# A change to a kernel

A Trainium2 kernel in raw Bass. Each change is traced through the code before it is run; then its result is given, and at the end why.

## The inputs

From the reference program:

~~~python
D_MODEL = 1024
BATCH = 1
SEQ = 512
DEPTH = 4
N_MIXERS = 3
EXPAND = 2
D_INNER = EXPAND * D_MODEL
POOL_WINDOWS = (2, 4, 8, 16)
N_POOL_GROUPS = len(POOL_WINDOWS)
POOL_GROUP = D_INNER // N_POOL_GROUPS
CONV_WIDTH = 3
N_HEADS = 16
QK_NOPE_DIM = 128
QK_ROPE_DIM = 64
V_HEAD_DIM = D_INNER // N_HEADS
Q_LORA_RANK = 384
KV_LORA_RANK = 256
MLA_IN_DIM = Q_LORA_RANK + KV_LORA_RANK + QK_ROPE_DIM + D_INNER
ATTN_SCALE = (QK_NOPE_DIM + QK_ROPE_DIM) ** -0.5
ROPE_BASE = 10000.0
Q_BLOCK = 128
NORM_EPS = 1e-6
MAX_POS_OFFSET = 1024
N_POOL = (DEPTH + 2) // 3
N_CONV = (DEPTH + 1) // 3
N_MLA = DEPTH // 3
DEPTH_2 = 1
HEAD_DIM = 64
SWA_HEADS = 4
SWA_KV_HEADS = 2
SWA_WINDOW = 128
SWA_BLOCK = 128
MOBA_HEADS = 4
MOBA_BLOCK = 256
MOBA_TOPK = 3
MOBA_QCHUNK = 64
DN_HEADS = 4
DN_HEAD_DIM = 128
DN_CONV = 4
DN_CHUNK = 64
D_FF = 2816
FFN_CONV = 3
NEG_INF = -1e30
SWA_Q = SWA_HEADS * HEAD_DIM
SWA_KV = SWA_KV_HEADS * HEAD_DIM
MOBA_W = MOBA_HEADS * HEAD_DIM
def setup_inputs(seed=0):
    out = dict(first_inputs(seed))
    for name, value in second_inputs(seed + 1).items():
        if name != "x":
            out[name + "_2"] = value
    return out
def setup_inputs(seed=0):
    import zlib
    import numpy as np
    out = dict(_drawn_inputs(seed))
    spreads = {}
    factors = {'mla_norm': 8.0,
     'mla_q_norm': 8.0,
     'mla_kv_norm': 8.0,
     'swa_sinks_2': 64.0,
     'ffn_conv_b_2': 3.436}
    for name, (base, spread) in spreads.items():
        noise = np.random.default_rng([zlib.crc32(name.encode()), seed]).standard_normal(out[name].shape)
        drawn = base * np.exp(spread * noise) if base else spread * noise
        out[name] = __import__('jax').numpy.asarray(drawn.astype(out[name].dtype))
    for name, factor in factors.items():
        out[name] = (out[name] * factor).astype(out[name].dtype)
    return out
~~~

## The kernel

This version passes the check below. Parts that the changes do not touch are left out, as marked.

~~~python
import concourse.bass as bass
import concourse.mybir as mybir
from contextlib import ExitStack
F32 = mybir.dt.float32
F32R = mybir.dt.float32r
I32 = mybir.dt.int32
ALU = mybir.AluOpType
ACT = mybir.ActivationFunctionType
AX = mybir.AxisListType
P = 128
S = 512
D = 1024
DI = 2048
DT = D // P
# ... lines 15 to 20 left out
SCALE = (128 + 64) ** -0.5
# ... lines 22 to 28 left out
CHUNK = 64
# ... lines 30 to 33 left out
BANKS = 4
# ... lines 35 to 37 left out
for _name, _n in (("pool_norm0", DT), ("pool_norm1", DT), ("conv_norm", DT), ("mla_norm", DT), ("final_norm", DT),
                  ("mix_pre", DT), ("mix_post", DT), ("ffn_pre", DT), ("ffn_post", DT),
                  ("pool_scale0", IT), ("pool_scale1", IT), ("conv_w", CONV * IT), ("q_norm", 3), ("kv_norm", 2),
                  ("ffn_conv_w", CONV * 2 * FT), ("ffn_conv_b", 2 * FT), ("dn_conv", 4 * 12), ("dn_norm", 1),
# ... lines 42 to 45 left out
CONSTS = {}
_at = 0
for _name, _n in (("ident", P), ("swap", P), ("causal", P), ("poolfix", 4 * PAD), ("freq", 2), ("phase", 2),
                  ("eps", 1), ("eps2", 1)):
    CONSTS[_name] = _at
    _at += _n
NCONSTS = _at
# ... lines 53 to 69 left out
        for blk in range(4 if p == 0 else 2 if p < HEAD_PAIRS - 1 else 0):
# ... lines 71 to 92 left out
        self.made = 0
# ... lines 94 to 102 left out
HEADS = range(4)
CHUNKS = S // CHUNK
PAIRS = 2 * CHUNKS
EARLY_OUT = 3
SPARE_BANK = 0
def mixer_steps():
    def each(*names):
        return [(n, h) for h in HEADS for n in names]
    pe = each("ssk") + each("ssq") + ["rowt"] + each("bb") + each("bg") + each("vt") + each("kt") + each("g1") + each("g2")
    pe += each("x1") + each("bg2")
    dve = ["ydt", "beta", "g", "cols"] + each("kf") + ["cd"] + each("kb")
    dve += [("qf", 0), ("qf", 1)] + each("dt") + [("qf", 2), ("qf", 3)] + each("kbe") + each("lt", "xt0") + each("at")
    dve += each("e1") + each("qd")
    act = each("zs") + ["tanh", "e1", "nega", "ln"] + each("sk") + each("sq") + each("rk") + ["cexp"] + each("rq") + ["ckd"]
    act += each("edt") + each("vb") + each("kd") + each("xc") + each("egl", "eg")
    for l in range(1, LEVELS):
        pe += each(f"y{l}") + each(f"p{l}")
        dve += (each(f"e{l + 1}") if l < LEVELS - 1 else []) + each(f"xt{l}")
        act += each(f"yc{l}") + ([("fill", 2 * l - 2), ("fill", 2 * l - 1)] if l <= BIASES // 2 else [])
    pe += [("s", 0)] + each("wh") + each("wt") + each("u") + [("s", 1), ("av", 0), ("av", 1), ("o", 0), ("su", 0), ("av", 2), ("av", 3)]
    act += each("nw") + [("avc", 0), ("avc", 1), ("ex", 0), ("oc", 0), ("avc", 2), ("avc", 3), ("ex", 1)]
    dve += [("mx", 0)] + each("uc") + [("mx", 1), ("st", 0), ("rs", 0)]
# ... lines 125 to 127 left out
    def valued(k):
        if k >= 0:
            pe.append(("pv", k))
            act.append(("mc", k))
    for c in range(1, CHUNKS):
        a, b = 2 * c, 2 * c + 1
        pe += [("s", a), ("nv", c), ("s", b)]
        act += [("ex", a)]
        turned(a - 2)
        pe += [("o", c)] + ([("su", c)] if c < CHUNKS - 1 else [])
# ... lines 138 to 158 stand in the diff
        self.times, self.pers, self.loop = times, pers, eng.Fori(0, times)
    def __enter__(self):
        i = self.loop.__enter__()
        for c, per in self.pers.items():
            c.enter(i, per)
        return i
    def __exit__(self, *a):
        self.loop.__exit__(*a)
# ... lines 167 to 176 left out
def program(nc, x_in, stream, params_in, consts_in, consts2_in, pos_in, out, phases):
    ctx = ExitStack()
    with ctx:
        def sb(name, shape, dt=F32, on=ctx):
            return on.enter_context(nc.sbuf_tensor(name, shape, dt))
        def sem(name):
            return ctx.enter_context(nc.semaphore(name))
        params = sb("params_sb", [P, NPARAMS])
        consts = sb("consts_sb", [P, NCONSTS])
        ones = sb("ones", [P, P])
# ... lines 187 to 189 left out
        x = sb("x_res", [P, DT, S])
        late = ExitStack()
        x_mat = sb("x_mat", [P, 4, 4, CHUNK], F32, late)
        y_mat = sb("y_mat", [P, 4, 4, CHUNK], F32, late)
        e_mat = sb("e_mat", [P, 4, 4, CHUNK], F32, late)
        eg = sb("eg", [P, 4, 4, P], F32, late)
        sb("behind_eg", [P, 4, 4, CHUNK], F32, late)
        v_tok = sb("v_tok", [P, 4, 3, P], F32, late)
        late.close()
        late = ExitStack()
        probs = sb("probs", [P, 3, 2, S], F32, late)
        osq = sb("osq", [P, 2, 4, P], F32, late)
        probs_t = sb("probs_t", [P, 2, 2, S], F32, late)
        late.close()
        late = ExitStack()
        v_heads = sb("v_heads", [P, 2, 4, S], F32, late)
        pr = sb("pr", [P, 2, 2, S], F32, late)
        pt = sb("pt", [P, 2, 2, S], F32, late)
        late.close()
        xh = sb("xh", [P, DT, S], F32R)
        xl = sb("xl", [P, DT, S], F32R)
        w_stage = sb("w_stage", [P, RING, S])
        w_hi = sb("w_hi", [P, RING, S], F32R)
# ... lines 213 to 217 left out
        std = sb("std", [P, S])
# ... lines 219 to 245 left out
        over = ExitStack()
# ... lines 247 to 267 left out
        over = ExitStack()
        mixed = sb("mixed", [P, DT, S], F32, over)
        kb, decay = mixed[:, 0:4, :], mixed[:, 4:8, :]
# ... lines 271 to 273 left out
        raw = sb("raw", [P, S], F32, over)
# ... lines 275 to 278 left out
        cy = sb("cy", [P, 2, S], F32, over)
# ... lines 280 to 284 left out
        sb("behind_xt", [P, 4, 4, CHUNK], F32, over)
        squares_over = ExitStack()
        squares8 = sb("squares8", [P, 8, S], F32, squares_over)
        squares_over.close()
        vbeta = sb("vbeta", [P, 4, 4, P], F32, over)
        kdec = sb("kdec", [P, 4, 4, P], F32, over)
        state = sb("state", [P, 4, P], F32, over)
        vnew = sb("vnew", [P, S], F32, over)
# ... lines 293 to 303 stand in the diff
        nega = sb("nega", [P, 1], F32, over)
        less_sinks = sb("less_sinks", [P, 4], F32, over)
        over.close()
        proj = ctx.enter_context(nc.psum_tensor("proj", [P, BANKS, S], F32))
        aux = ctx.enter_context(nc.psum_tensor("aux", [P, 4, S], F32))
        loaded = [sem("loaded0"), sem("loaded1")]
        norm_loaded = sem("norm_loaded")
        consts_loaded = sem("consts_loaded")
# ... lines 312 to 360 left out
        gated = sem("gated")
        x_scaled = sem("x_scaled")
        mix_pe, mix_dve, mix_act = sem("mix_pe"), sem("mix_dve"), sem("mix_act")
        PE_STEP, DVE_STEP, ACT_STEP = (Steps(names) for names in mixer_steps())
        def banks(i):
            return proj[:, i, :] if i < BANKS else aux[:, i - BANKS, :]
        def blocks_of(ap):
            return ap.rearrange("p (b k) -> p b k", k=P)
        def level(l):
            return consts2[:, l * CHUNK:l * CHUNK + CHUNK].unsqueeze(1).broadcast_to([P, 4, CHUNK])
        def head_bank(h, i):
            return (aux if i == 0 else proj)[:, h, :]
# ... lines 373 to 376 left out
        def lower_of(h):
            return compact(kb[:, h, :])
        def within_of(h):
            return compact(kf[:, h, :])
        def pair_of(k):
            tl, qb = k // 4, k % 4
            first = max(qb - 1, 0) if tl < 2 else 0
# ... lines 384 to 391 stand in the diff
            return (tl, tl + 2) if tl < 2 else (2 * tl - 4, 2 * tl - 3)
        def bias_of(k, head):
            w = pair_of(k)[3]
            return bias_a[:, head, 2 * P - w:] if k < 8 else bias_b[:, head, 4 * P - w:]
        block = ctx.enter_context(nc.Block())
        def par(name, f):
            at = f + PARAMS[name]
            return params[:, bass.ds(at, 1)]
        def con(name, n=1, at=0):
            return consts[:, CONSTS[name] + at:CONSTS[name] + at + n]
# ... lines 402 to 405 left out
        def up_bank(j):
            return proj[:, 2 + j % 2, :]
# ... lines 408 to 421 left out
        def score_banks(qb, w):
            return aux[:, 2 * (qb % 2):2 * (qb % 2) + 2, 0:w]
# ... lines 424 to 426 left out
        MAXIMUM, BIAS, SUM, INVERSE = range(4)
# ... lines 428 to 456 left out
        def _(pool):
            pool.memset(ones[:, :], 1.0).then_inc(stage_free, RING)
# ... lines 459 to 491 left out
            for k in range(PAIRS - 1):
                w = pair_of(k)[3]
                pool.wait_ge(mix_dve, DVE_STEP["rs", k])
# ... lines 495 to 498 left out
                if k % 4 == 3 or k == PAIRS - 2:
                    blk = min(k // 4, 3)
                    pool.wait_ge(mix_act, ACT_STEP["osq", blk])
                    pool.tensor_tensor(mixed[:, 4:8, blk * P:blk * P + P], mixed[:, 4:8, blk * P:blk * P + P],
                                       zc[:, :, blk * P:blk * P + P], ALU.mult).then_inc(gated, 1)
            lo_units(n, units - n)
        @block.tensor
        def _(pe):
# ... lines 507 to 561 left out
            def stats():
                if two_sums[0]:
                    pe.wait_ge(both_done, 1)
                    pe.matmul(aux[:, 1, :], ones[:, :], ssum_gain[:, :], start=True, stop=True).then_inc(stat_done, 1)
                    squares.up(DT)
                pe.wait_ge(ssum_done, squares.up(DT))
                pe.matmul(aux[:, 0, :], ones[:, :], ssum[:, :], start=True, stop=True).then_inc(stat_done, 1)
            def latent_attention():
# ... lines 570 to 574 left out
                pe.matmul(aux[:, 0, :], ones[:, :], ssum[:, :], start=True, stop=True).then_inc(stat_done, 1)
                pe.wait_ge(norm_done, 2)
                pe.matmul(aux[:, 1, :], ones[:, :], sum_kv[:, :], start=True, stop=True).then_inc(stat_done, 1)
# ... lines 578 to 581 left out
                pe.matmul(aux[:, 2, :], con("swap", P), q_sin[:, :], start=True, stop=True).then_inc(extra_done, 1)
# ... lines 583 to 608 left out
                def swap_up():
                    j = next(ups)
                    up_free(pe, j)
                    pe.matmul(up_bank(j), con("swap", P), q_sin[:, :], start=True, stop=True).then_inc(up_done, 1)
                def v_up(blk, last):
# ... lines 614 to 616 left out
                    o, toks = up_bank(j), slice(blk * P, blk * P + P)
# ... lines 618 to 732 left out
            def made(ins, name):
                ins.then_inc(mix_pe, 1)
                PE_STEP.next(name)
# ... lines 736 to 762 left out
            def delta_products():
# ... lines 764 to 767 left out
                for h in HEADS:
                    pe.wait_ge(heads_in, 12 + 2 * (h + 1))
                    pe.wait_ge(mix_act, ACT_STEP["sk", h])
                    made(pe.matmul(head_bank(h, 0), ones[:, :], squares8[:, 4 + h, :], start=True, stop=True), ("ssq", h))
                tiles(1)
                pe.wait_ge(mix_dve, DVE_STEP["g"])
                pe.wait_ge(mix_act, ACT_STEP["sq", 3])
# ... lines 775 to 779 left out
                for h in HEADS:
                    if h == 0:
                        pe.wait_ge(mix_dve, DVE_STEP["cols"])
                    made(spread_row(h, 0, h), ("bb", h))
                tiles(1)
                for h in HEADS:
                    pe.wait_ge(mix_dve, DVE_STEP["kb", h])
# ... lines 787 to 794 left out
                for h in HEADS:
                    pe.wait_ge(mix_act, ACT_STEP["edt", h])
                    made(per_block(h, 0, None, lambda blk: vf[:, h, blk * P:blk * P + P], turn=True), ("vt", h))
                tiles(1)
                for h in HEADS:
                    pe.wait_ge(mix_act, ACT_STEP["vb", h])
                    made(per_block(h, 0, None, lambda blk: kf[:, h, blk * P:blk * P + P], turn=True), ("kt", h))
                tiles(1)
                for h in HEADS:
                    pe.wait_ge(mix_act, ACT_STEP["kd", h])
                    made(per_chunk(h, 0, tokens_of(kf, h), tokens_of(kb, h)), ("g1", h))
                tiles(1)
                for h in HEADS:
                    pe.wait_ge(mix_dve, DVE_STEP["lt", h])
                    made(per_chunk(h, 0, tokens_of(kf, h), tokens_of(qf, h)), ("g2", h))
                tiles(1)
            def inverse():
                for h in HEADS:
                    pe.wait_ge(mix_dve, DVE_STEP["at", h])
# ... lines 814 to 817 left out
                for l in range(1, LEVELS):
                    for h in HEADS:
                        if l == 1:
                            pe.wait_ge(mix_act, ACT_STEP["xc", h])
                            pe.wait_ge(mix_dve, DVE_STEP["qd", h])
                        else:
                            pe.wait_ge(mix_dve, DVE_STEP[f"xt{l - 1}", h])
                        made(per_chunk(h, 1, chunk_of(e_mat, h), chunk_of(x_mat, h)), (f"y{l}", h))
                    for h in HEADS:
                        pe.wait_ge(mix_act, ACT_STEP[f"yc{l}", h])
# ... lines 828 to 832 left out
                for half in range(2):
                    for first in (0, 2):
                        pair = ((first, CHUNK * half), (first + 1, CHUNK - CHUNK * half))
                        for h, r in pair:
                            if half:
                                pe.wait_ge(mix_pe, PE_STEP["wh", first + 1])
                            else:
                                pe.wait_ge(mix_dve, DVE_STEP[f"xt{LEVELS - 1}", h])
                        for blk in range(4):
                            for h, r in pair:
                                mm = pe.matmul(head_bank(h, 0)[:, blk * P + r:blk * P + r + CHUNK],
                                               blocks_of(vf[:, h, :])[r:r + CHUNK, blk, :], xt[r:r + CHUNK, h, blk, :],
# ... lines 845 to 847 left out
                for h in HEADS:
                    if h >= 2:
                        pe.wait_ge(mix_act, ACT_STEP["nw", h - 2])
# ... lines 851 to 855 left out
            def attend(k):
                _, qb, first, w = pair_of(k)
                tl = k // 4
                if k == 1:
                    pe.wait_ge(mix_dve, DVE_STEP["uc", 1])
                if k >= 2:
                    pe.wait_ge(mix_act, ACT_STEP["ex", k - 2])
                for t in range(2):
                    part = slice(64 * t, 64 * t + 64)
# ... lines 865 to 868 left out
            def new_values(c):
                r = CHUNK * (c % 2)
                toks = slice(c * CHUNK, c * CHUNK + CHUNK)
                pe.wait_ge(mix_dve, DVE_STEP["st", c - 1])
                for h in HEADS:
                    mm = pe.matmul(aux[r:r + CHUNK, 0, h * P:h * P + P], vf[:, h, toks], state[:, h, :],
                                   start=(h == 0), stop=True, skip_group_check=True)
                made(mm, ("nv", c))
            def output_and_update(c, last_value):
                blk, r = c // 2, CHUNK * (c % 2)
                toks = slice(c * CHUNK, c * CHUNK + CHUNK)
                if c:
                    pe.wait_ge(mix_act, ACT_STEP["oc", c - 1] if last_value < 0 else
                               max(ACT_STEP["oc", c - 1], ACT_STEP["mc", last_value]))
                    for h in HEADS:
                        pe.matmul(aux[:, 1, h * CHUNK:h * CHUNK + CHUNK], state[:, h, :], qf[:, h, toks],
                                  start=(h == 0), stop=False, skip_group_check=True)
                    pe.wait_ge(mix_dve, DVE_STEP["vn", c])
                else:
                    pe.wait_ge(mix_dve, DVE_STEP["uc", 3])
                def values_of(h):
                    return vnew[r:r + CHUNK, h * P:h * P + P] if c else vbeta[0:CHUNK, h, 0, :]
                for h in HEADS:
                    mm = pe.matmul(aux[:, 1, h * CHUNK:h * CHUNK + CHUNK], values_of(h), within_of(h)[r:r + CHUNK, blk, :],
                                   start=(c == 0 and h == 0), stop=True, skip_group_check=True)
                made(mm, ("o", c))
                if c < CHUNKS - 1:
                    for h in HEADS:
                        mm = pe.matmul(aux[:, 0, h * P:h * P + P], kdec[r:r + CHUNK, h, blk, :], values_of(h),
                                       start=(h == 0), stop=True, skip_group_check=True)
                    made(mm, ("su", c))
            def turn_values_in(blk):
                if blk < 2:
                    pe.wait_ge(mix_act, ACT_STEP["nw", 2 + blk])
                else:
                    pe.wait_ge(mix_act, ACT_STEP["avc", blk - 2])
                for i, v in enumerate((a_kv[:, 1, :], b_v[:, 0, :], b_v[:, 1, :])):
                    mm = pe.transpose(aux[:, 2 + blk % 2, i * P:i * P + P], v[:, blk * P:blk * P + P], con("ident", P))
                made(mm, ("av", blk))
            def turn(k):
                w = pair_of(k)[3]
                pe.wait_ge(mix_act, ACT_STEP["pc", k - 1] if k else ACT_STEP["avc", 3])
                if k < PAIRS - 1:
                    pe.wait_ge(pair_scaled, k + 1)
                else:
                    pe.wait_ge(mix_dve, DVE_STEP["scaled"])
                for t in range(2):
                    for kb_ in range(w // P):
                        mm = pe.transpose(aux[:, 2 + t, kb_ * P:kb_ * P + P],
                                          probs[:, k % 3, t, kb_ * P:kb_ * P + P], con("ident", P))
                made(mm, ("t", k))
            def values(k, outputs_read):
# ... lines 921 to 923 left out
                pe.wait_ge(mix_act, max(ACT_STEP["pc", k], ACT_STEP["oc", outputs_read]))
                if k:
                    pe.wait_ge(mix_act, ACT_STEP["mc", k - 1])
                for kb_ in range(w // P):
                    for t, head in enumerate(pair_heads(tl)):
                        at = 64 * t if tl < 2 else P + 64 * head
                        mm = pe.matmul(aux[64 * t:64 * t + 64, 1, 2 * P:3 * P],
                                       v_tok[:, first // P + kb_, at // P, at % P:at % P + 64],
# ... lines 932 to 946 stand in the diff
                inverse()
                attend(1)
                turn_values_in(0)
                turn_values_in(1)
                output_and_update(0, -1)
                turn_values_in(2)
                turn_values_in(3)
                for c in range(1, CHUNKS):
                    a, b = 2 * c, 2 * c + 1
                    attend(a)
                    new_values(c)
                    attend(b)
                    turn(a - 2)
# ... lines 960 to 1000 stand in the diff
                for t in range(TOGETHER):
                    b = k * TOGETHER + t
                    if b % 4 == 0:
                        pe.wait_ge(stage_free, unit.now(1 + RING))
                    o, slot, cols = proj[:, (tile.n + t) % BANKS, :], unit.n % RING, slice(b % 4 * P, b % 4 * P + P)
                    pe.matmul(o, w_hi[:, slot, cols], hi, start=(k == 0), stop=False)
                    pe.matmul(o, w_hi[:, slot, cols], lo, start=False, stop=False)
# ... lines 1008 to 1011 left out
            def together(tiles_of, first_wait, ks):
                pe.wait_ge(taken, tile.now(TOGETHER))
                for k in range(ks):
                    first_wait(k)
                    hi, lo = tiles_of(k)
                    for t in range(TOGETHER):
# ... lines 1018 to 1020 left out
                        o, slot, cols = proj[:, (tile.n + t) % BANKS, :], unit.n % RING, slice(b % 4 * P, b % 4 * P + P)
# ... lines 1022 to 1063 left out
        def _(act):
# ... lines 1065 to 1078 left out
            def square(of, gain=1.0):
                if sqs.n > 1:
                    act.wait_ge(ssum_done, sqs.now() - 1)
                act.activation(sq[:, sqs.n % 2, :], of, ACT.Square, scale=gain).then_inc(sq_done, 1)
                sqs.up()
            def residual_tile(f, gain, twice=False):
                square(x[:, f, :])
                if twice:
                    square(x[:, f, :], par("final_norm", f))
                if gain:
                    operand_hi(f, gain, twice)
            def operand_hi(f, gain, twice=False):
                act.activation(xh[:, f, :], x[:, f, :], ACT.Identity,
                               scale=gain_both[:, bass.ds(f, 1)] if twice else par(gain, f)).then_inc(xh_done, 1)
                hs.up()
            def deviation(ahead, twice=False):
                if ahead:
                    his(4)
                act.activation(warm[:, :], ones[:, 0:1], ACT.Ln)
                if twice:
                    stds.up()
                    act.wait_ge(stat_done, stds.n)
                    act.activation(std[:, :], aux[:, 1, :], ACT.Ln, bias=con("eps2"), scale=1.0 / D).then_inc(log_done, 1)
                    act.wait_ge(log_done, logs.up())
                    act.activation(rstd[:, :], std[:, :], ACT.Exp, scale=-0.5).then_inc(std_done, 1)
                    stds.up()
                    act.wait_ge(stat_done, stds.n)
                    act.activation(r_final[:, :], aux[:, 0, :], ACT.Ln, bias=con("eps"), scale=1.0 / D).then_inc(log_done, 1)
                    act.wait_ge(log_done, logs.up())
                    act.activation(r_final[:, :], r_final[:, :], ACT.Exp, scale=-0.5).then_inc(std_done, 1)
# ... lines 1109 to 1111 left out
                act.activation(std[:, :], aux[:, 0, :], ACT.Ln, bias=con("eps"), scale=1.0 / D).then_inc(log_done, 1)
                act.wait_ge(log_done, logs.up())
                act.activation(rstd[:, :], std[:, :], ACT.Exp, scale=-0.5).then_inc(std_done, 1)
# ... lines 1115 to 1146 left out
            def latent_attention():
# ... lines 1148 to 1154 left out
                for bank, n, to in ((0, 384, std), (1, 256, std_kv)):
                    stds.up()
                    act.wait_ge(stat_done, stds.n)
                    act.activation(to[:, :], aux[:, bank, :], ACT.Sqrt, bias=con("eps"), scale=1.0 / n).then_inc(std_done, 1)
                his(2)
                for f in range(5):
# ... lines 1161 to 1164 left out
                    act.activation(lat_h[:, f, :], lat[:, f, :], ACT.Identity, scale=gain_f).then_inc(lath_done, 1)
# ... lines 1166 to 1182 left out
                def expo(p, qb):
# ... lines 1184 to 1187 left out
                    for h in range(2):
                        e = act.activation(pr[:, qb % 2, h, 0:w], score_banks(qb, w)[:, h, :], ACT.Exp,
                                           bias=stat(BIAS, qb)[:, h:h + 1], scale=SCALE, accum_out=stat(SUM, qb)[:, h:h + 1])
# ... lines 1191 to 1233 left out
            def hybrid_mixer():
                act.dma_start(consts2[:, :], consts2_in).then_inc(consts2_loaded, 16)
                ins, convs = Count(), Count()
                def made(i, name):
                    i.then_inc(mix_act, 1)
                    act.wait_ge(mix_act, ACT_STEP.next(name))
                def conv_tile(to, square_to=None):
                    act.wait_ge(conv_done, convs.up())
                    act.activation(to, cy[:, (convs.n - 1) % 2, :], ACT.Silu).then_inc(heads_in, 1)
                    ins.up()
                    if square_to is not None:
                        act.wait_ge(heads_in, ins.now())
                        act.activation(square_to, to, ACT.Square).then_inc(heads_in, 1)
# ... lines 1247 to 1269 left out
                act.wait_ge(mix_dve, DVE_STEP["ydt"])
                made(act.activation(raw[0:4, :], raw[0:4, :], ACT.Tanh, scale=0.5), "tanh")
                his_of(1)
                made(act.activation(absy[32:36, :], absy[32:36, :], ACT.Exp, scale=-1.0), "e1")
                made(act.activation(nega[32:36, :], params[32:36, PARAMS["a_log"]:PARAMS["a_log"] + 1], ACT.Exp), "nega")
                made(act.activation(absy[32:36, :], absy[32:36, :], ACT.Ln, bias=ones[32:36, 0:1]), "ln")
                for h in HEADS:
                    act.wait_ge(mix_pe, PE_STEP["ssk", h])
                    made(act.activation(squares8[:, h, :], head_bank(h, 0), ACT.Ln, bias=con("eps")), ("sk", h))
                his_of(1)
                for h in HEADS:
                    act.wait_ge(mix_pe, PE_STEP["ssq", h])
                    made(act.activation(squares8[:, 4 + h, :], head_bank(h, 0), ACT.Ln, bias=con("eps")), ("sq", h))
                for h in HEADS:
                    made(act.activation(squares8[:, h, :], squares8[:, h, :], ACT.Exp, scale=-0.5), ("rk", h))
                his_of(1)
                act.wait_ge(mix_dve, DVE_STEP["cols"])
                made(act.activation(ceg[:, :, :], cols[:, :, 32:36], ACT.Exp), "cexp")
                for h in HEADS:
                    made(act.activation(squares8[:, 4 + h, :], squares8[:, 4 + h, :], ACT.Exp, scale=-0.5), ("rq", h))
                his_of(1)
                act.wait_ge(mix_dve, DVE_STEP["cd"])
                made(act.activation(ckd[:, :, :], ckd[:, :, :], ACT.Exp), "ckd")
                his_of(1)
                for h in HEADS:
                    act.wait_ge(mix_dve, DVE_STEP["dt", h])
                    made(act.activation(decay_of(h), decay_of(h), ACT.Exp), ("edt", h))
                his_of(1)
                for h in HEADS:
                    act.wait_ge(mix_pe, PE_STEP["vt", h])
                    for blk in range(4):
                        ins = act.activation(vbeta[:, h, blk, :], head_bank(h, 0)[:, blk * P:blk * P + P], ACT.Copy,
                                             scale=cols[:, blk, h:h + 1])
                    made(ins, ("vb", h))
                his_of(1)
                for h in HEADS:
                    act.wait_ge(mix_dve, DVE_STEP["kbe", h])
                    for blk in range(4):
                        ins = act.activation(kdec[:, h, blk, :], head_bank(h, 0)[:, blk * P:blk * P + P], ACT.Copy,
                                             scale=ckd[:, blk, h:h + 1])
                    made(ins, ("kd", h))
                his_of(3)
                for h in HEADS:
                    act.wait_ge(mix_pe, PE_STEP["x1", h])
                    made(act.activation(x_mat[:, h, :, :], compact(head_bank(h, 0)), ACT.Copy), ("xc", h))
                for h in HEADS:
                    act.wait_ge(mix_pe, PE_STEP["bg2", h])
                    made(act.activation(egl[:, h, :], head_bank(h, 1)[:, CHUNK - 1::CHUNK], ACT.Exp), ("egl", h))
                    made(act.activation(eg[:, h, :, :], blocks_of(head_bank(h, 1)), ACT.Exp), ("eg", h))
                for l in range(1, LEVELS):
                    for h in HEADS:
                        act.wait_ge(mix_pe, PE_STEP[f"y{l}", h])
                        made(act.activation(y_mat[:, h, :, :], compact(head_bank(h, 1)), ACT.Copy), (f"yc{l}", h))
                    if l == 1:
                        act.wait_ge(consts2_loaded, 16)
                        act.wait_ge(mix_dve, DVE_STEP["e1", 3])
                    for i in range(2 * l - 2, 2 * l) if l <= BIASES // 2 else ():
# ... lines 1327 to 1330 left out
                        made(act.activation(to, dist, ACT.Copy, scale=-slope), ("fill", i))
                for h in HEADS:
                    act.wait_ge(mix_pe, PE_STEP["wt", h])
                    made(act.activation(vf[:, h, :], head_bank(h, 0), ACT.Copy, scale=-1.0), ("nw", h))
                def values_in(blk):
                    act.wait_ge(mix_pe, PE_STEP["av", blk])
                    made(act.activation(v_tok[:, blk, :, :], blocks_of(aux[:, 2 + blk % 2, 0:3 * P]), ACT.Copy), ("avc", blk))
                def exponentials(k):
                    tl, w = k // 4, pair_of(k)[3]
                    act.wait_ge(mix_dve, DVE_STEP["mx", k])
                    if k >= 2:
                        act.wait_ge(pair_scaled, k - 1)
                    for t in range(2):
                        e = act.activation(probs[:, k % 3, t, 0:w], pair_scores(k)[:, t, :], ACT.Exp, scale=-1.0,
                                           bias=soft[:, k % 2, 0, t:t + 1], accum_out=soft[:, k % 2, 1, t:t + 1])
                    if tl < 2:
                        for t in range(2):
                            sink = PARAMS["sinks"] + 2 * tl + t
                            e = act.activation(soft[:, k % 2, 2, t:t + 1], params[:, sink:sink + 1], ACT.Exp,
                                               bias=soft[:, k % 2, 0, t:t + 1])
                    made(e, ("ex", k))
                def turned(k):
                    w = pair_of(k)[3]
                    act.wait_ge(mix_pe, PE_STEP["t", k])
                    made(act.activation(probs_t[:, k % 2, :, 0:w], aux[:, 2:4, 0:w], ACT.Copy), ("pc", k))
                def outputs_in(c):
                    act.wait_ge(mix_pe, PE_STEP["o", c])
                    made(act.activation(mixed[:, 4:8, c * CHUNK:c * CHUNK + CHUNK],
                                        aux[:, 1, 0:4 * CHUNK].rearrange("p (h k) -> p h k", k=CHUNK), ACT.Copy), ("oc", c))
                def valued(k):
# ... lines 1361 to 1363 left out
                    act.wait_ge(mix_pe, PE_STEP["pv", k])
                    made(act.activation(mixed[:, tl, qb * P:qb * P + P], aux[:, 1, 2 * P:3 * P], ACT.Copy), ("mc", k))
                    if qb == 3 and tl < 3:
                        hi_of_mixed(tl)
                def hi_of_mixed(k):
                    act.activation(act_h[:, k, :], mixed[:, k, :], ACT.Copy).then_inc(ah_done, 1)
# ... lines 1370 to 1373 left out
                values_in(2)
                values_in(3)
                exponentials(1)
                for c in range(1, CHUNKS):
                    a, b = 2 * c, 2 * c + 1
                    exponentials(a)
                    turned(a - 2)
# ... lines 1381 to 1400 stand in the diff
            act.dma_start(x[:, 1, :], x_in[:, 1, :]).then_inc(x_loaded[1], 16)
            act.dma_start(x[:, 2:4, :], x_in[:, 2:4, :]).then_inc(x_loaded[2], 16)
            act.wait_ge(stage_free, RING)
            act.activation(warm[:, :], ones[:, 0:1], ACT.Square)
            act.wait_ge(norm_loaded, 16)
            for f in range(DT):
                act.wait_ge(x_loaded[f if f < 2 else f // 2 + 1], 16)
# ... lines 1408 to 1410 left out
                if f == 4:
                    act.dma_start(params[:, DT:], params_in[:, DT:]).then_inc(consts_loaded, 16)
                    act.dma_start(consts[:, :], consts_in).then_inc(consts_loaded, 16)
# ... lines 1414 to 1419 left out
            for n, ph in enumerate(phases):
# ... lines 1421 to 1461 left out
                if ph == "ffn":
                    def gated(f, units=4):
# ... lines 1464 to 1469 left out
                    gated(0, 2)
                    gated(1, 2)
                    with Rolled(act, FT // 2 - 1, {unit: 8, tile: 4, gates: 2, silus: 2, prods: 2}) as i:
                        for t in range(2):
                            gated(i * 2 + (2 + t))
                    out_tiles_of_y(6)
        @block.vector
        def _(dve):
# ... lines 1478 to 1482 left out
            def bank(n_units):
                unit.up(n_units)
                dve.wait_ge(slot_free, unit.now() + RING)
                return proj[:, tile.n % BANKS, :]
# ... lines 1487 to 1499 left out
            def operand_lo(f, gain, twice=False):
                dve.wait_ge(xh_done, hs.up())
                dve.scalar_tensor_tensor(xl[:, f, :], x[:, f, :], gain_both[:, bass.ds(f, 1)] if twice else par(gain, f),
# ... lines 1503 to 1572 left out
            def latent_attention():
# ... lines 1574 to 1599 left out
                for t in range(IT):
# ... lines 1601 to 1608 left out
                    if t == 13:
                        dve.wait_ge(extra_done, 1)
                        dve.tensor_tensor(k_rot[:, :], k_rot[:, :], aux[:, 2, :], ALU.add).then_inc(k_rot_done, 1)
# ... lines 1612 to 1638 left out
                def normalise(p, qb):
# ... lines 1640 to 1643 left out
                    dve.reciprocal(stat(INVERSE, qb), stat(SUM, qb)).then_inc(sums_done, 1)
# ... lines 1645 to 1647 left out
                def gated_heads(p):
                    dve.wait_ge(pv_done, 4 * p + 4)
                    for h in range(2):
                        dve.tensor_tensor(og[:, h, :], proj[:, h, :], zs[:, 2 * p + h, :], ALU.mult).then_inc(og_done, 1)
# ... lines 1652 to 1695 left out
            def hybrid_mixer():
# ... lines 1697 to 1715 left out
                def made(ins, name):
                    ins.then_inc(mix_dve, 1)
                    dve.wait_ge(mix_dve, DVE_STEP.next(name))
# ... lines 1719 to 1732 left out
                def take_tile():
                    to, i, scale = next(rest_tiles)
                    take(dve.scalar_tensor_tensor(to[:, i, :], bank(2), scale, rstd[:, :], ALU.mult, ALU.mult))
                def normed(to, h, lengths, name, step):
                    dve.wait_ge(mix_act, ACT_STEP[step, h])
# ... lines 1738 to 1746 left out
                dve.wait_ge(mix_act, ACT_STEP["tanh"])
                made(dve.tensor_scalar(rows[0:4, :], raw[0:4, :], 0.5, 0.5, ALU.mult, ALU.add), "beta")
                dve.wait_ge(mix_act, ACT_STEP["ln"])
# ... lines 1750 to 1756 left out
                dve.wait_ge(mix_pe, PE_STEP["rowt"])
# ... lines 1758 to 1763 left out
                dve.wait_ge(mix_act, ACT_STEP["cexp"])
                link(dve.tensor_tensor(cbe[:, :, :], cols[:, :, 0:4], ceg[:, :, :], ALU.mult))
                made(dve.tensor_tensor(ckd[:, :, :], cols[:, :, 64:68], cols[:, :, 32:36], ALU.subtract), "cd")
                for h in HEADS:
                    dve.wait_ge(mix_pe, PE_STEP["bb", h])
# ... lines 1769 to 1773 left out
                mask_t = consts2[:, CONSTS2["mask_t"]:CONSTS2["mask_t"] + CHUNK].unsqueeze(1).broadcast_to([P, 4, CHUNK])
                ident_c = consts2[:, CONSTS2["ident_c"]:CONSTS2["ident_c"] + CHUNK].unsqueeze(1).broadcast_to([P, 4, CHUNK])
                for h in HEADS:
                    dve.wait_ge(mix_pe, PE_STEP["bg", h])
                    link(dve.tensor_tensor(decay_of(h), compact(head_bank(h, 0)),
                                           cols[:, :, 32 + h:33 + h].broadcast_to([P, 4, CHUNK]), ALU.subtract))
# ... lines 1780 to 1784 left out
                for h in HEADS:
                    dve.wait_ge(mix_pe, PE_STEP["kt", h])
# ... lines 1787 to 1791 left out
                for h in HEADS:
                    dve.wait_ge(mix_pe, PE_STEP["g1", h])
# ... lines 1794 to 1797 left out
                for h in HEADS:
                    dve.wait_ge(mix_pe, PE_STEP["g2", h])
# ... lines 1800 to 1803 left out
                for h in HEADS:
                    dve.wait_ge(mix_act, ACT_STEP["eg", h])
                    made(dve.tensor_tensor(blocks_of(qf[:, h, :]), blocks_of(qf[:, h, :]), eg[:, h, :, :], ALU.mult), ("qd", h))
                for l in range(1, LEVELS):
                    if l < LEVELS - 1:
                        for h in HEADS:
                            dve.wait_ge(mix_pe, PE_STEP[f"y{l}", h])
                            made(dve.tensor_tensor(e_mat[:, h, :, :], lower_of(h), level(l + 1), ALU.mult), (f"e{l + 1}", h))
                    for h in HEADS:
                        dve.wait_ge(mix_pe, PE_STEP[f"p{l}", h])
# ... lines 1814 to 1819 left out
                def scale_of(k):
                    sums = soft[:, k % 2, 1, :]
                    dve.wait_ge(mix_act, ACT_STEP["ex", k])
                    if k < 8:
                        link(dve.tensor_tensor(sums, sums, soft[:, k % 2, 2, :], ALU.add))
                    made(dve.reciprocal(sums, sums), ("rs", k))
                def maxima(k):
                    tl, w = k // 4, pair_of(k)[3]
                    dve.wait_ge(mix_pe, PE_STEP["s", k])
# ... lines 1829 to 1834 left out
                def lo_of_mixed(k):
                    als.up()
                    dve.wait_ge(ah_done, als.now())
                    dve.tensor_tensor(act_l[:, k, :], mixed[:, k, :], act_h[:, k, :].bitcast(F32),
                                      ALU.subtract).then_inc(al_done, 1)
                def scaled_x(f):
                    dve.scalar_tensor_tensor(x[:, f, :], x[:, f, :], par("final_norm", f), r_final[:, :],
                                             ALU.mult, ALU.mult).then_inc(x_scaled, 1)
                dve.wait_ge(mix_act, ACT_STEP["fill", BIASES - 1])
                def update_state(c):
                    dve.wait_ge(mix_pe, PE_STEP["su", c])
                    for h in HEADS:
                        if c:
                            ins = dve.scalar_tensor_tensor(state[:, h, :], state[:, h, :], egl[:, h, c:c + 1],
                                                           aux[:, 0, h * P:h * P + P], ALU.mult, ALU.add)
                        else:
                            ins = dve.tensor_copy(state[:, h, :], aux[:, 0, h * P:h * P + P])
                    made(ins, ("st", c))
                maxima(0)
                for h in HEADS:
                    dve.wait_ge(mix_pe, PE_STEP["u", h])
                    made(dve.tensor_copy(vbeta[:, h, :, :], blocks_of(update_bank(h))), ("uc", h))
# ... lines 1857 to 1860 left out
                for c in range(1, CHUNKS):
# ... lines 1862 to 1864 left out
                    dve.wait_ge(mix_pe, PE_STEP["nv", c])
                    made(dve.tensor_tensor(blocks_of(vnew[r:r + CHUNK, :]), blocks_of(aux[r:r + CHUNK, 0, :]),
                                           vbeta[r:r + CHUNK, :, c // 2, :], ALU.add), ("vn", c))
                    maxima(a)
                    maxima(b)
                    if c < CHUNKS - 1:
                        update_state(c)
                    scale_of(a)
                    scaled_x(c)
                    if c in (4, 6):
                        lo_of_mixed((c - 4) // 2)
                scale_of(PAIRS - 1)
                for t in range(2):
                    ins = dve.tensor_scalar(probs[:, (PAIRS - 1) % 3, t, :], probs[:, (PAIRS - 1) % 3, t, :],
# ... lines 1879 to 1896 stand in the diff
            dve.wait_ge(taken, BANKS)
            dve.wait_ge(slot_free, RING)
            dve.memset(rstd[:, :], 0.0).then_inc(ready, 1)
            dve.wait_ge(ready, 1)
            for f in range(DT):
                operand_lo(f, NORM_OF[phases[0]])
            for f in range(DT):
                add_square()
            deviation()
            for n, ph in enumerate(phases):
# ... lines 1907 to 1910 left out
                if ph.startswith("pool"):
                    link(dve.memset(upad[:, :, 0:PAD], 0.0))
                    for g, w in enumerate(WINDOWS):
                        for t in range(4):
# ... lines 1915 to 1918 left out
                            link(dve.tensor_tensor(wsum[:, 0:PAD], wsum[:, 0:PAD], con("poolfix", PAD, PAD * g),
# ... lines 1920 to 1924 left out
                    with Rolled(dve, 4, {unit: 12, tile: 8, silus: 4, als: 4}) as g:
                        for t in range(4):
                            take(dve.tensor_tensor(z4[:, t, :], bank(2), rstd[:, :], ALU.mult))
                        for t in range(4):
                            b = bank(1)
                            dve.wait_ge(silu_done, silus.up())
                            take(dve.scalar_tensor_tensor(prod[:, :], b, par("pool_scale" + ph[-1], g * 4 + t),
# ... lines 1932 to 1934 left out
                if ph == "conv":
                    link(dve.memset(qpad[:, 0:2], 0.0))
                    with Rolled(dve, IT, {unit: 8, tile: 4, silus: 1, als: 1, prods: 1, step: 5}) as f:
# ... lines 1938 to 1940 left out
                        link(dve.tensor_scalar(yb[:, :], qpad[:, 0:S], par("conv_w", f), None, ALU.mult))
                        for k in (1, 2):
                            link(dve.scalar_tensor_tensor(yb[:, :], qpad[:, k:k + S], par("conv_w", f + IT * k),
# ... lines 1944 to 1960 left out
                if ph == "ffn":
                    link(dve.memset(gpad[:, :, 0:2], 0.0))
                    def conv3(t, f):
                        take(dve.tensor_tensor(gpad[:, t, 2:2 + S], bank(2), rstd[:, :], ALU.mult))
                        link(dve.tensor_scalar(yg[:, t, :], gpad[:, t, 0:S], par("ffn_conv_w", f),
                                               par("ffn_conv_b", f), ALU.mult, ALU.add))
                        link(dve.scalar_tensor_tensor(yg[:, t, :], gpad[:, t, 1:1 + S], par("ffn_conv_w", f + 2 * FT),
                                                      yg[:, t, :], ALU.mult, ALU.add))
                        return dve.scalar_tensor_tensor(yg[:, t, :], gpad[:, t, 2:2 + S],
                                                        par("ffn_conv_w", f + 4 * FT), yg[:, t, :], ALU.mult, ALU.add)
# ... lines 1971 to 2080 left out
def pack(a, phases):
# ... lines 2082 to 2101 left out
    consts = np.zeros((P, NCONSTS), np.float32)
# ... lines 2103 to 2146 left out
~~~

## The check

Each version is built for the chip and then run in the instruction-level simulator with its race detector on. The run must end, and the outputs must be finite and agree with the reference within bounds. A version can fail by a data race, a semaphore race, a deadlock, NaN or inf, wrong values, a read of memory that it has not written, or a refusal by the build. The simulator fills memory that was never written with NaN and refuses most reads of bytes that still belong to an earlier tile.

## Change 1, to the kernel above

~~~diff
--- before.py
+++ after.py
@@ -138,21 +138,20 @@
         act += [("oc", c)] + ([("osq", c // 2)] if c % 2 else []) + [("ex", b)]
         valued(a - 3)
         turned(b - 2)
-        if c % 2 == 0:
-            pe += [("osum", c // 2 - 1)]
         valued(b - 3)
         dve += [("rs", a - 1), ("vn", c), ("mx", a), ("mx", b)] + ([("st", c)] if c < CHUNKS - 1 else []) + [("rs", a)]
-    pe += [("osum", CHUNKS // 2 - 1)]
-    act += ["osqrt"]
+    pe += [("ns", 0), ("ns", 1)]
+    act += [("nl", 0), ("nl", 1)]
     turned(PAIRS - 2)
+    pe += [("ns", 2)]
+    act += [("nl", 2)]
     valued(PAIRS - 3)
     turned(PAIRS - 1)
-    pe += ["ornt"]
+    pe += [("ns", 3)]
+    act += [("nl", 3)] + each("nr")
     valued(PAIRS - 2)
-    pe += [("ob", 0), ("ob", 1)]
     valued(PAIRS - 1)
-    pe += [("ob", 2), ("ob", 3)]
-    dve += [("rs", PAIRS - 1), "scaled", "orc", "orn"] + each("on")
+    dve += [("rs", PAIRS - 1), "scaled"] + each("on")
     return pe, dve, act
 class Rolled:
     def __init__(self, eng, times, pers):
@@ -293,11 +292,10 @@
         consts2 = sb("consts2_sb", [P, NCONSTS2], F32, over)
         cpad = sb("cpad", [P, 4 + S], F32, over)
         cols = sb("cols", [P, 4, 68], F32, over)
-        rc = sb("rc", [P, 16], F32, over)
         ceg = sb("ceg", [P, 4, 4], F32, over)
         cbe = sb("cbe", [P, 4, 4], F32, over)
         ckd = sb("ckd", [P, 4, 4], F32, over)
-        absy, rn = std, raw
+        absy = std
         bias_a = cy.rearrange("p a (h k) -> p (a h) k", k=2 * P)
         egl = sb("egl", [P, 4, 8], F32, over)
         soft = sb("soft", [P, 2, 3, 2], F32, over)
@@ -384,8 +382,10 @@
             return tl, qb, first * P, (qb + 1 - first) * P
         def pair_scores(k):
             return proj[:, 2 * (k % 2):2 * (k % 2) + 2, 0:pair_of(k)[3]]
-        def norm_bank(h):
-            return proj[:, SPARE_BANK, :] if h == 1 else aux[:, h, :]
+        def squares_of(blk):
+            return osq[:, blk, :, :] if blk < 2 else blocks_of(cy[:, blk - 2, :])
+        def norm_bank(blk):
+            return aux[:, 0, :] if blk % 2 else proj[:, SPARE_BANK, :]
         def update_bank(h):
             return proj[:, 2 + h, :] if h < 2 else aux[:, h - 2, :]
         def pair_heads(tl):
@@ -932,15 +932,9 @@
                                        probs_t[:, k % 2, t, kb_ * P:kb_ * P + P],
                                        start=(kb_ == 0), stop=(kb_ == w // P - 1), skip_group_check=True)
                 made(mm, ("pv", k))
-            def output_sums(n, last_value):
-                pe.wait_ge(mix_act, ACT_STEP["osq", n])
-                if last_value >= 0:
-                    pe.wait_ge(mix_act, ACT_STEP["mc", last_value])
-                for h in HEADS:
-                    col = 3 * P + 4 * n + h
-                    mm = pe.matmul(aux[:, 1, col:col + 1], osq[:, n % 2, h, :], ones[:, 0:1],
-                                   start=True, stop=True, skip_group_check=True)
-                made(mm, ("osum", n))
+            def output_sums(blk):
+                pe.wait_ge(mix_act, ACT_STEP["osq", blk] if blk < 2 else max(ACT_STEP["osq", blk], ACT_STEP["nl", blk - 2]))
+                made(pe.matmul(norm_bank(blk), ones[:, :], squares_of(blk), start=True, stop=True), ("ns", blk))
             def hybrid_mixer():
                 project_in(14)
                 delta_products()
@@ -960,41 +954,31 @@
                     output_and_update(c, a - 4)
                     values(a - 3, c)
                     turn(b - 2)
-                    if c % 2 == 0:
-                        output_sums(c // 2 - 1, a - 3)
                     values(b - 3, c)
-                output_sums(CHUNKS // 2 - 1, PAIRS - 4)
+                pe.wait_ge(mix_act, ACT_STEP["ex", PAIRS - 2])
+                pe.wait_ge(mix_dve, DVE_STEP["vn", CHUNKS - 1])
+                output_sums(0)
+                output_sums(1)
                 pe.wait_ge(mix_act, ACT_STEP["ex", PAIRS - 1])
                 assert (tile.n + TOGETHER) % BANKS == SPARE_BANK
                 pe.wait_ge(taken, tile.now(TOGETHER))
                 out_products(0)
                 turn(PAIRS - 2)
+                output_sums(2)
                 out_products(1)
-                pe.wait_ge(mix_act, ACT_STEP["osqrt"])
                 values(PAIRS - 3, CHUNKS - 1)
                 turn(PAIRS - 1)
-                pe.wait_ge(mix_dve, DVE_STEP["orc"])
-                for blk in range(4):
-                    mm = pe.transpose(aux[0:4, 0, blk * P:blk * P + P], rc[:, blk * 4:blk * 4 + 4], con("ident", P))
-                made(mm, "ornt")
+                output_sums(3)
                 out_products(2)
                 values(PAIRS - 2, CHUNKS - 1)
-                pe.wait_ge(mix_dve, DVE_STEP["orn"])
-                norm_rows(0)
-                norm_rows(1)
                 values(PAIRS - 1, CHUNKS - 1)
-                norm_rows(2)
-                norm_rows(3)
                 for k in range(EARLY_OUT, DT):
                     out_products(k)
                 tile.up(TOGETHER)
-                pe.wait_ge(mix_dve, DVE_STEP["on", 1])
+                pe.wait_ge(mix_act, ACT_STEP["nl", 2])
                 for t in range(DT - TOGETHER):
                     products(tile.n % BANKS, DT, of_mixed)
                 al.up(DT)
-            def norm_rows(h):
-                made(pe.matmul(norm_bank(h), consts[0:4, CONSTS["ident"] + h:CONSTS["ident"] + h + 1]
-                               .broadcast_to([4, P]), rn[0:4, :], start=True, stop=True), ("ob", h))
             def out_products(k):
                 pe.wait_ge(al_done, al.n + k + 1)
                 hi, lo = of_mixed(k)
@@ -1381,20 +1365,27 @@
                     outputs_in(c)
                     if c % 2:
                         toks = slice(c // 2 * P, c // 2 * P + P)
-                        made(act.activation(osq[:, c // 2 % 2, :, :], mixed[:, 4:8, toks], ACT.Square), ("osq", c // 2))
+                        made(act.activation(squares_of(c // 2), mixed[:, 4:8, toks], ACT.Square), ("osq", c // 2))
                     exponentials(b)
                     valued(a - 3)
                     turned(b - 2)
                     valued(b - 3)
-                act.wait_ge(mix_pe, PE_STEP["osum", 3])
-                made(act.activation(rc[:, :], aux[:, 1, 3 * P:3 * P + 16], ACT.Sqrt, bias=con("eps"), scale=1.0 / P), "osqrt")
+                def norm_log(blk):
+                    act.wait_ge(mix_pe, PE_STEP["ns", blk])
+                    made(act.activation(squares_of(blk), blocks_of(norm_bank(blk)), ACT.Ln, bias=con("eps"), scale=1.0 / P), ("nl", blk))
+                norm_log(0)
+                norm_log(1)
                 turned(PAIRS - 2)
+                norm_log(2)
                 valued(PAIRS - 3)
                 turned(PAIRS - 1)
+                norm_log(3)
+                for blk in range(4):
+                    made(act.activation(squares_of(blk), squares_of(blk), ACT.Exp, scale=-0.5), ("nr", blk))
                 valued(PAIRS - 2)
                 valued(PAIRS - 1)
+                act.wait_ge(mix_dve, DVE_STEP["on", 3])
                 for k in range(4, DT):
-                    act.wait_ge(mix_dve, DVE_STEP["on", k - 4])
                     hi_of_mixed(k)
                 hi_of_mixed(3)
             act.dma_start(params[:, 0:DT], params_in[:, 0:DT]).then_inc(norm_loaded, 16)
@@ -1879,18 +1870,14 @@
                                             soft[:, (PAIRS - 1) % 2, 1, t:t + 1], None, ALU.mult)
                 made(ins, "scaled")
                 lo_of_mixed(2)
-                dve.wait_ge(mix_act, ACT_STEP["osqrt"])
-                made(dve.reciprocal(rc[:, :], rc[:, :]), "orc")
-                dve.wait_ge(mix_pe, PE_STEP["ornt"])
-                made(dve.tensor_copy(rn[0:4, :], aux[0:4, 0, :]), "orn")
-                dve.wait_ge(gated, 4)
-                for h in HEADS:
-                    dve.wait_ge(mix_pe, PE_STEP["ob", h])
-                    made(dve.scalar_tensor_tensor(mixed[:, 4 + h, :], mixed[:, 4 + h, :], par("dn_norm", 0), norm_bank(h),
-                                                  ALU.mult, ALU.mult), ("on", h))
-                    if h:
-                        lo_of_mixed(3 + h)
-                lo_of_mixed(7)
+                for blk in range(4):
+                    toks = slice(blk * P, blk * P + P)
+                    dve.wait_ge(mix_act, ACT_STEP["nr", blk])
+                    dve.wait_ge(gated, blk + 1)
+                    made(dve.scalar_tensor_tensor(mixed[:, 4:8, toks], mixed[:, 4:8, toks], par("dn_norm", 0), squares_of(blk),
+                                                  ALU.mult, ALU.mult), ("on", blk))
+                for k in range(4, DT):
+                    lo_of_mixed(k)
                 lo_of_mixed(3)
             dve.memset(ssum[:, :], 0.0).then_inc(taken, BANKS)
             dve.memset(std[:, :], 0.0).then_inc(slot_free, RING)
~~~

### Trace

**Step 1. Hunks in order.**
- `mixer_steps`: drops `osum`, `osqrt`, `ornt`, `ob`, `orc`, `orn`. Adds `ns`, `nl`, `nr`, four of each. `on` stays and is now indexed by block.
- Allocation: `rc` (64 bytes per partition) and the alias `rn` go.
- Helpers: `squares_of(blk)` is `osq` for blocks 0 and 1, `cy` for 2 and 3. `norm_bank` is proj bank 0 for even blocks, aux bank 0 for odd ones.
- PE: `output_sums` becomes one all-ones matmul per block. The tail is reordered and `norm_rows` is gone.
- ACT: `osq` goes to `squares_of`. `norm_log` (Ln), then Exp, are added. One wait on `("on", 3)` replaces four.
- DVE: `on` works per token block with `squares_of`, waiting on `nr` and `gated`.

**Step 2. Do the step lists match the issue order?**
PE code after the loop: ns0, ns1, turn 14, ns2, values 13, turn 15, ns3, values 14, values 15. List: ns0, ns1, t14, ns2, pv13, t15, ns3, pv14, pv15. Equal.
ACT code: nl0, nl1, pc14, nl2, mc13, pc15, nl3, nr0..3, mc14, mc15. The list is the same, `each("nr")` giving four.
DVE: rs15, scaled, on0..on3, equal.
In the loop, removing `osum` from list and code leaves t(a-2), o, su, pv(a-3), t(b-2), pv(b-3) on both sides. The counts are consistent.

**Step 3. Does writing `cy` destroy biases still needed?**
`bias_a` is `cy` rearranged to 4 rows of 256 and covers all of it. `bias_of` uses `bias_a` only for `k < 8`. `osq` 2 is written at c=5 and `osq` 3 at c=7.
At c=5 ACT has already run `exponentials(10)`, which does `act.wait_ge(mix_dve, DVE_STEP["mx", 10])`. DVE self-waits in `made`, so mx7, the last reader through `bias_a`, is complete. The write is ordered after it. The conv use of `cy` and the fills come far earlier.

**Step 4. The `osq` bytes.**
`osq` sits at offset 12288 of the overlay, 4096 bytes, after `probs` (3·2·512·4 = 12288). Blocks 0 and 1 took halves 0 and 1 before as well. Blocks 2 and 3 no longer reuse those halves, so the sums can come late.
The overlay lies under `xh` and `xl`, which are allocated after `late.close()`: `xh` spans 16384 bytes, so `osq` is its last quarter. Could the next phase's `operand_hi` overwrite squares that DVE still reads? ACT issues it later, and before that stands `act.wait_ge(mix_dve, DVE_STEP["on", 3])`, after DVE's last read. The PE reads ended before nl. That line closes it.

**Step 5. Proj bank 0.**
`pair_scores(14)` is proj banks 0 and 1; pair 15 has 2 and 3. PE waits `ex` 14 before ns0; `ex` 14 itself waited mx14, so both readers of bank 0 are finished. ns0 is free to write.
ns2 writes the same bank after `ACT_STEP["nl", 0]`, the read of ns0. `out_products` uses the TOGETHER banks before SPARE_BANK; `(tile.n + TOGETHER) % BANKS == SPARE_BANK` is asserted, so bank 0 is the next one after them. After `tile.up(TOGETHER)` the first `products` takes bank 0 behind `ACT_STEP["nl", 2]`, the last norm read there.
The Trainium skill's PSUM page says two engines in one bank and quadrant at once is an error even at different addresses. Every handover here has a completed read between.

**Step 6. Aux bank 0.**
Its last loop use is nv7, read by vn7; c=7 has no `su`. PE waits `DVE_STEP["vn", CHUNKS - 1]`, which also follows st6. ns1 then writes, nl1 reads, and ns3 waits `max(osq 3, nl 1)`. The later `stats()` write to aux 0 depends on projected tiles, which need `al_done`, hence on3, nr3 and nl3. Ordered.

**Step 7. Waits that left with the removed blocks.**
The `osqrt` wait before `values(13)` guarded a read of aux bank 1, columns from 384. That read is gone; `values` still waits mc and oc, which are bank 1's remaining readers. The `mc` wait in the old `output_sums` likewise guarded bank 1 only. The `orc` wait guarded the transpose of `rc`, also gone. `hi_of_mixed(4..7)` reads whole rows, thus all four blocks; the on3 wait covers on0..on2, because DVE waits for each in turn.

**Step 8. Deadlock across the tail.**
PE at ns0 needs ex14, vn7 and osq0, all inside the loop. ACT at nl0 needs ns0. PE then waits ex15, which ACT passed in c=7, and al_done for row 0, produced by DVE at c=4.
turn 14 needs pc13 and Pool's fifteenth `pair_scaled`. ns2 needs osq2 and nl0. ACT pc14 needs t14, nl2 needs ns2. values 13 needs mc12. turn 15 needs pc14 and `scaled`. ACT mc13 needs pv13, pc15 needs t15, nl3 needs ns3, which PE issues before `out_products(2)`.
Row 2's low part is issued by DVE before the `on` loop, with its high part from `valued(11)` in c=7. values 14 needs mc13; values 15 needs mc14. ACT then waits on3, and DVE's on3 needs nr3 and `gated` 4. DVE's `lo_of_mixed(4)` comes after all `on`, while ACT produces row 4 after on3. No cycle.

**Step 9. Pool gating.**
Pool multiplies block blk of `mixed[:, 4:8]` after osq blk, then increments `gated`, at k=3, 7, 11, 14. DVE's on blk waits `gated` at blk+1. Meanwhile Pool may work on another block, which is other columns. No overlap.

**Step 10. Values and operand rules.**
The ones matmul sums the 128 partitions per (head, token) and puts the sum on every partition; this is the sum the old column form made. Ln with scale 1/128 and bias eps, then Exp at -0.5, gives the inverse root, as `deviation` already does. `on` multiplies matching [128, 4, 128] views.
Output is 512 fp32, one bank. The moving operand has three dims against a flat output; each row is 512 contiguous elements, so the counts agree. Whether the builder compares dims rather than counts is not printed.
ACT reading PSUM and DVE taking SBUF inputs are legal. nl overwrites the squares only after waiting for ns; nr works in place after the self-wait in `made`.
Order of high and low parts: 4, 5, 6, 7, 3 on both ACT and DVE, as before.

**Step 11. Forecast.**
No fault was found. The riskiest new access is `osq` for blocks 2 and 3 into `cy`, over `bias_a`, closed by the mx wait in `exponentials`. Next is the bank 0 reuse, closed by the waits on `ex` 14 and `nl` 2. What remains is the unseen handling of the three-dimensional moving operand. The version is expected to pass.

Verdict before the run: it passes the check (chance of passing: 87 in 100).

### Result

The version passed the check. It also gave the right result on a Trainium2 chip.

## Why change 1 passed

A near version failed with a data race:

~~~text
RaceCondition: Single-core race (core 0)
WRITE(probs_t) without proper synchronization with prior op READ(v_tok) which is PE instruction #7760, but this WRITE is only synchronized with PE instructions through #7759.
Prior Instruction I-6021 :  PE Matmult wait:S[mix_act]>=92 out=[dt.float32@aux_set+768:[[2048, 64], [1, 128]]] in=[dt.float32@probs_t_set:[[2048, 128], [1, 128]], dt.float32@v_tok_set:[[1536, 128], [1, 64]]] start_tensor_calc=True stop_tensor_calc=True tile_size=(128, 64) tile_position=(0, 0) 
[cut]
~~~

From that version to this one (the hunks that bear on the fault; 5 others are left out):

~~~diff
--- before.py
+++ after.py
@@ -198,5 +198,5 @@
         late = ExitStack()
         probs = sb("probs", [P, 3, 2, S], F32, late)
-        osq = sb("osq", [P, 4, 4, P], F32, late)
+        osq = sb("osq", [P, 2, 4, P], F32, late)
         probs_t = sb("probs_t", [P, 2, 2, S], F32, late)
         late.close()
@@ -383,4 +383,6 @@
         def pair_scores(k):
             return proj[:, 2 * (k % 2):2 * (k % 2) + 2, 0:pair_of(k)[3]]
+        def squares_of(blk):
+            return osq[:, blk, :, :] if blk < 2 else blocks_of(cy[:, blk - 2, :])
         def norm_bank(blk):
             return aux[:, 0, :] if blk % 2 else proj[:, SPARE_BANK, :]
~~~

The easiest place to break is the storage for four blocks of squares, because the `late` overlays share bytes. In the first overlay `x_mat`, `y_mat`, `e_mat` (4096 bytes each), `eg` (8192) and `behind_eg` (4096) put `v_tok` at 24576, running to 30720. In the second, `probs` takes 12288 and `osq` as `[P, 2, 4, P]` takes 4096, so `probs_t` covers 16384 to 24576 and ends exactly where `v_tok` begins.

The near version's `osq` as `[P, 4, 4, P]` takes 8192. `probs_t` then covers 20480 to 28672, and its second slot lies on the first 4096 bytes of `v_tok`. The message shows this: a WRITE to `probs_t` against a PE matmul's READ of `v_tok`. The write is likely the `turned` copy of an odd pair. `values` keeps reading `v_tok` to the end, so such a copy would also put wrong bytes there (not run on a chip).

The passing version leaves `osq` at two blocks, and `squares_of` sends blocks 2 and 3 to `cy`. That store follows `exponentials(10)`, whose wait on `DVE_STEP["mx", k]` comes after maximum 7; `bias_of` returns `bias_a` only for `k < 8`. The deciding rule comes from the code's allocation order and from the message: overlaid bytes need ordered accesses.

The trace in hindsight. The forecast was right. Step 3 decided it: it closed the reuse of `cy`, though who reads the bias rests on left-out lines of `maxima`. Step 4 placed `osq` correctly at 12288 with 4096 bytes, but followed only its overlap with `xh`; it did not place `probs_t` against `v_tok`, the neighbours that the near version made collide. The pass settles for the builder the doubt in step 10 about the three-dimensional moving operand, and agrees with the bank handovers of steps 5 and 6, where the value of TOGETHER is not printed.

To carry over. When a buffer in a stack of overlaid allocations is enlarged or given more blocks, add up the offsets of everything allocated after it and compare them with the live buffers of the other overlay on the same bytes.
